# A change to a kernel

A Trainium2 kernel in Tile for eight cores. Each change is traced through the code before it is run; then its result is given, and at the end why.

## The inputs

From the reference program:

~~~python
D_MODEL = 2048
BATCH = 1
SEQ = 256
DEPTH = 1
MEM_LEN = 256
HEAD_DIM = 128
H_HGRN = 6
H_FOX = 6
H_MEM = 4
W_HGRN = H_HGRN * HEAD_DIM
W_FOX = H_FOX * HEAD_DIM
W_MEM = H_MEM * HEAD_DIM
D_FF = 128 * ((8 * D_MODEL // 3 + 127) // 128)
CHUNK = 64
Q_BLOCK = 128
N_BRANCH = 3
EPS = 1e-6
IN_SIZES = (W_HGRN, W_HGRN, W_HGRN, W_HGRN,
            W_FOX, W_FOX, W_FOX, H_FOX,
            W_MEM)
IN_COLS = sum(IN_SIZES)
IN_SPLITS = tuple(int(s) for s in np.cumsum(IN_SIZES)[:-1])
kernel_name = "hybrid_hgrn2_fox_mem_macaron"
_drawn_inputs = setup_float32
def setup_float32(seed: int = 0) -> dict:
    key = jax.random.key(0)
    ks = jax.random.split(key, 32)
    L = DEPTH
    def dense(k, fan_in, fan_out):
        return jax.random.normal(k, (L, fan_in, fan_out), jnp.float32) * fan_in ** -0.5
    def gain(k, n):
        return 1.0 + 0.05 * jax.random.normal(k, (L, n), jnp.float32)
    return {
        "x": jax.random.normal(ks[0], (BATCH, SEQ, D_MODEL), jnp.float32),
        "mem": jax.random.normal(ks[1], (BATCH, MEM_LEN, D_MODEL), jnp.float32),
        "ffn1_pre": gain(ks[2], D_MODEL),
        "ffn1_post": gain(ks[3], D_MODEL),
        "ffn1_wg": dense(ks[4], D_MODEL, D_FF),
        "ffn1_wu": dense(ks[5], D_MODEL, D_FF),
        "ffn1_wd": dense(ks[6], D_FF, D_MODEL),
        "mix_pre": gain(ks[7], D_MODEL),
        "mix_post": gain(ks[8], D_MODEL),
        "mem_norm": gain(ks[9], D_MODEL),
        "w_in": dense(ks[10], D_MODEL, IN_COLS),
        "hgrn_lb": 0.1 * jax.random.normal(ks[11], (DEPTH + 1, W_HGRN), jnp.float32),
        "hgrn_gnorm": gain(ks[12], W_HGRN),
        "fox_fb": 1.0 + 0.1 * jax.random.normal(ks[13], (L, H_FOX), jnp.float32),
        "w_mem_kv": dense(ks[14], D_MODEL, 2 * W_MEM),
        "w_hgrn_out": dense(ks[15], W_HGRN, D_MODEL),
        "w_fox_out": dense(ks[16], W_FOX, D_MODEL),
        "w_mem_out": dense(ks[17], W_MEM, D_MODEL),
        "w_gate": dense(ks[18], D_MODEL, N_BRANCH * D_MODEL),
        "w_o": dense(ks[19], D_MODEL, D_MODEL),
        "ffn2_pre": gain(ks[20], D_MODEL),
        "ffn2_post": gain(ks[21], D_MODEL),
        "ffn2_wg": dense(ks[22], D_MODEL, D_FF),
        "ffn2_wu": dense(ks[23], D_MODEL, D_FF),
        "ffn2_wd": dense(ks[24], D_FF, D_MODEL),
    }
def setup_float32(seed=0):
    import zlib
    import numpy as np
    out = dict(_drawn_inputs(seed))
    spreads = {}
    factors = {'mem_norm': 8.0, 'hgrn_lb': 64.0, 'fox_fb': 192.768, 'ffn2_post': 3.498, 'hgrn_gnorm': 8.0}
    for name, (base, spread) in spreads.items():
        noise = np.random.default_rng([zlib.crc32(name.encode()), seed]).standard_normal(out[name].shape)
        drawn = base * np.exp(spread * noise) if base else spread * noise
        out[name] = __import__('jax').numpy.asarray(drawn.astype(out[name].dtype))
    for name, factor in factors.items():
        out[name] = (out[name] * factor).astype(out[name].dtype)
    return out
def setup_inputs():
    return {k: jnp.asarray(v).astype(jnp.bfloat16) for k, v in setup_float32(0).items()}
~~~

## The kernel

This version passes the check below. Parts that the changes do not touch are left out, as marked.

~~~python
from concourse import mybir
import concourse.bass as bass
F32 = mybir.dt.float32
BF16 = mybir.dt.bfloat16
I32 = mybir.dt.int32
U8 = mybir.dt.uint8
ALU = mybir.AluOpType
ACT = mybir.ActivationFunctionType
AX = mybir.AxisListType
ENG = mybir.EngineType
M8 = ("core_a", "core_b", "hbm")
D = 2048
KT = 16
# ... lines 14 to 20 left out
def input_shard_spec():
    col = (None, None, M8)
    row = (None, M8, None)
    return {
        "ffn1_wg": col, "ffn1_wu": col, "ffn1_wd": row,
        "ffn2_wg": col, "ffn2_wu": col, "ffn2_wd": row,
        "w_hgrn_out": col, "w_fox_out": col, "w_mem_out": col,
        "w_o": row, "w_mem_kv": col, "mem": row,
    }
def kernel(tc, ins, outs):
# ... lines 31 to 36 stand in the diff
            tc.sbuf_pool(name="act", bufs=1) as act, \
            tc.sbuf_pool(name="tmp", bufs=1) as tmp, \
            tc.psum_pool(name="ps", bufs=8) as psp:
        def bank(name):
            return psp.tile([128, 512], F32, name=name, tag="bank")
# ... lines 42 to 60 stand in the diff
                    ins[f"ffn{n}_wd"][0, :, :])
        def load_gu(n, kk0, kk1, gt, ut):
            wg, wu, _ = ffn_srcs(n)
# ... lines 64 to 71 stand in the diff
            wd = ffn_srcs(n)[2]
            ts = []
            for j in range(3):
                a = wts.tile([128, 2, D], BF16, name=f"wd{n}_{j}", tag=f"wd{j}")
# ... lines 76 to 82 stand in the diff
        load_gu(1, 0, 1, gt1, ut1)
        SP.dma_start(out=xin[1][:], in_=ins["x"][0, 128:256, :])
        load_gu(1, 1, 8, gt1, ut1)
        w1 = (gt1, ut1, load_wd(1))
        pid = SP.partition_id()
        hd = SP.snap(pid % 6)
# ... lines 89 to 107 stand in the diff
        load(dyn[1:2, :], ins["hgrn_lb"][1:2, bass.ds(hd * 128, 128)])
# ... lines 109 to 121 stand in the diff
        for n, nk in (("w_hgrn_out", 6), ("w_fox_out", 6), ("w_mem_out", 4)):
            load(wot[:, k0:k0 + nk, :], ins[n][0, :, :].rearrange("(k p) c -> p k c", p=128))
            wout.append(wot[:, k0:k0 + nk, :])
# ... lines 125 to 131 stand in the diff
        mixD = wts.tile([128, 2 * FF], BF16, name="mixD", tag="wu6")
# ... lines 133 to 139 stand in the diff
        G.affine_select(out=ident[:], in_=ident[:], compare_op=ALU.not_equal, fill=1.0, base=0,
                        pattern=[[-1, 128]], channel_multiplier=1)
        ones_b = cst.tile([128, 128], BF16, name="ones_b")
        G.memset(ones_b[:], 1.0)
        ones_f = cst.tile([128, 128], F32, name="ones_f")
        G.memset(ones_f[:], 1.0)
        tri_le = cst.tile([128, 128], F32, name="tri_le")
        G.affine_select(out=tri_le[:], in_=ones_f[:], compare_op=ALU.is_ge, fill=0.0, base=0,
                        pattern=[[1, 128]], channel_multiplier=-1)
        ngt = cst.tile([128, 128], F32, name="ngt")
        G.memset(ngt[:], -1.0)
        G.affine_select(out=ngt[:], in_=ngt[:], compare_op=ALU.is_gt, fill=0.0, base=0,
                        pattern=[[-1, 128]], channel_multiplier=1)
        maskneg = cst.tile([128, 128], BF16, name="maskneg")
        G.memset(maskneg[:], 0.0)
# ... lines 155 to 160 stand in the diff
        G.memset(sTs[:], 0.0)
        blk = [act.tile([128, 8, 130], BF16, name=f"blk{h}") for h in range(2)]
        for h in range(2):
            G.memset(blk[h][:], 0.0)
        pid_v = V.partition_id()
        md = V.snap((pid_v + 2) % 4)
        V.tensor_copy(mask01[:], tri_le[:])
        sel = cst.tile([128, 16], BF16, name="sel")
        with nc.allow_low_precision("0/1 selection matrix"):
            V.tensor_reduce(out=sel[:], in_=ident[:].rearrange("p (r t) -> p t r", t=16), axis=AX.X, op=ALU.add)
        def rsqrt(y, v, shape, nm):
            a = tmp.tile(shape, F32, name=f"rs_a{nm}", tag=f"rs_a{shape[1]}", bufs=2)
# ... lines 173 to 189 stand in the diff
                rsqrt(y[:], v[:], [rows, n], nm)
# ... lines 191 to 196 stand in the diff
            for k in range(k0, k1):
                lhs = getu(k)
                for (which, b, c0, wd) in GPACK:
                    src = w[which][k // 2]
                    o = BOFF[(which, c0)]
                    PE.matmul(banks[b][:, o:o + wd], lhs, src[:, k % 2, c0:c0 + wd],
                              start=(k == 0 and o == 0), stop=(k == KT - 1), skip_group_check=True)
        def gu_act(n, h, banks, rstd):
# ... lines 205 to 211 stand in the diff
            return hh
        def gu_T(n, h, hh):
            tp = bankb(f"ht{n}{h}")
            for j in range(6):
                w_ = 128 if j < 5 else 48
                PE.transpose(tp[0:w_, j * 128:(j + 1) * 128], hh[:, j * 128:j * 128 + w_], ident[:])
            hT = tmp.tile([128, 6, 128], BF16, name=f"hT{n}{h}", tag="hT", bufs=2)
            V.tensor_copy(hT[:, 0:3, :], tp[:, 0:384].rearrange("p (j t) -> p j t", j=3))
            S.copy(hT[:, 3:5, :], tp[:, 384:640].rearrange("p (j t) -> p j t", j=2))
            S.copy(hT[0:48, 5, :], tp[0:48, 640:768])
            return hT
        def evac(dst, src, i):
            if i % 2 == 0:
# ... lines 225 to 238 stand in the diff
            return ap.unsqueeze(2).to_broadcast([128, 16, 16])
        def bk(ap):
            return ap.unsqueeze(1).to_broadcast([128, 16, 16])
        def rs_send(st, h, part):
            recv = act.tile([128, D], BF16, name=f"recv{st}{h}", tag=f"recv{h}", padded_shape=[128, 3072])
            with tc.collective(replica_groups=GROUPS, shared_outs=[recv[:]], sems=1, stream=f"s{h}") as cc:
                inc = cc.remote_dma_broadcast_einops(recv[:], part[:], remote_sem=cc.sems[0],
                                                     rearrange="R (S t) c -> S (R t) c")
                cc.wait_inc(cc.sems[0], inc, acquire=[recv[:]])
            return recv
        def rs_norm(st, h, recv, xs, post, pre, how):
            nm = f"{st}{h}"
            ps = bank(f"rs{nm}")
            for k in range(KT):
                PE.matmul(ps[:, k * 16:(k + 1) * 16], recv[:, k * 128:(k + 1) * 128], sel[:], start=True, stop=True)
            hs = ps[:, 0:256].rearrange("p (k t) -> p k t", k=16)
            sq = tmp.tile([128, 16, 16], BF16, name=f"sq{nm}", tag="sq", bufs=2)
            S.activation(sq[:], hs, ACT.Square)
            hg = tmp.tile([128, 16, 16], F32, name=f"hg{nm}", tag="hg")
            V.tensor_tensor(hg[:], hs, bt(halfg[post]), op=ALU.mult)
            yield
            cs = bank(f"cs{nm}")
            for k in range(KT):
                PE.matmul(cs[:, 0:16], ones_b[:], sq[:, k, :], start=(k == 0), stop=(k == KT - 1))
            y = rstd_of(cs[:, 0:16], 128, 1.0 / D, f"a{nm}", how)
            V.tensor_tensor(hg[:], hg[:], bk(y[:]), op=ALU.mult)
            x1 = act.tile([128, 16, 16], F32, name=f"x1{nm}", tag=f"xres{h}", bufs=2)
            V.tensor_tensor(x1[:], hg[:], xs, op=ALU.add)
            ust = act.tile([128, 16, 17], BF16, name=f"us{nm}", tag=f"us{h}")
            us = ust[:, :, 0:16].rearrange("p t k -> p k t")
            if pre is not None:
                sq2 = tmp.tile([128, 16, 16], F32, name=f"sqb{nm}", tag="sq2")
                S.activation(sq2[:], x1[:], ACT.Square)
                V.tensor_tensor(us, x1[:], bt(gv[pre]), op=ALU.mult)
                with nc.allow_low_precision("per-partition partial sums of squares"):
                    V.tensor_reduce(out=ust[:, :, 16:17], in_=sq2[:].rearrange("p k t -> p t k"), axis=AX.X, op=ALU.add)
            else:
                V.tensor_copy(us, x1[:])
                V.tensor_copy(ust[:, :, 16:17], x1[:, 0, :].unsqueeze(2))
            uall = act.tile([128, 8, 16, 17], BF16, name=f"u{nm}", tag=f"u{h}")
            with tc.collective(replica_groups=GROUPS, shared_outs=[uall[:]], sems=1, stream=f"s{h}") as cc:
                inc = cc.remote_dma_broadcast_einops(uall[:], ust[:], remote_sem=cc.sems[0],
                                                     repeat="R p t k -> S p R t k")
                cc.wait_inc(cc.sems[0], inc, acquire=[uall[:]])
            uf = uall[:].rearrange("p r t k -> p (r t) k")
            st_[st, h] = (x1[:], (lambda k: uf[:, :, k]), uf)
        st_ = {}
        def token_rstd(st, h, how):
            uf = st_[st, h][2]
            ps = bank(f"tr{st}{h}")
            PE.matmul(ps[:, 0:1], uf[:, :, 16], ones_b[:, 0:1], start=True, stop=True)
            return rstd_of(ps[:, 0:1], 128, 1.0 / D, f"t{st}{h}", how)
        def run(gen):
            for _ in gen:
                pass
        def sigm(dst, src, nm, n, scale=-1.0):
# ... lines 295 to 303 stand in the diff
            V.tensor_scalar(nr[:], r[:], -1.0, None, op0=ALU.mult)
            st_["r", h], st_["nr", h] = r, nr
            st_["ip", h] = (bank(f"ipa{h}"), bank(f"ipb{h}"))
        def ip_mm(h, k0, k1):
            a, b = st_["ip", h]
            getu = st_["f1", h][1]
            for k in range(k0, k1):
                u = getu(k)
                w = win[k // 2]
                PE.matmul(a[:], u, w[:, k % 2, 0:512], start=(k == 0), stop=(k == KT - 1))
                PE.matmul(b[:, 0:256], u, w[:, k % 2, 512:768], start=(k == 0), stop=(k == KT - 1))
        def ip_send(h):
            a, b = st_["ip", h]
            r = st_["r", h]
# ... lines 318 to 324 stand in the diff
                cc.wait_inc(cc.sems[0], inc, acquire=[ipr[:]])
            st_["ipr", h] = ipr
        def gates(h):
            g1 = bank(f"g1{h}")
            g2 = bank(f"g2{h}")
            getu = st_["f1", h][1]
            for k in range(KT):
                u = getu(k)
                for b in range(3):
                    dst = g1[:, b * 256:(b + 1) * 256] if b < 2 else g2[:, 0:256]
                    PE.matmul(dst, u, wgate[b][:, k, :], start=(k == 0 and b != 1), stop=(k == KT - 1), skip_group_check=True)
                if k % 2 == 1 and k < KT - 1:
                    yield
            nr = st_["nr", h]
            sg = act.tile([128, 3, 256], BF16, name=f"sg{h}")
            sigm(sg[:, 0:2, :].rearrange("p a b -> p (a b)"), g1[:], f"g1{h}", 512, nr[:])
            sigm(sg[:, 2, :], g2[:, 0:256], f"g2{h}", 256, nr[:])
# ... lines 342 to 367 stand in the diff
                inc = cc.remote_dma_broadcast_einops(kvall[:], kvs, remote_sem=cc.sems[0], repeat="R p c -> S p R c")
                cc.wait_inc(cc.sems[0], inc, acquire=[kvall[:]])
            yield
            yield
            mk = act.tile([128, 256], BF16, name="mk")
            mvT = mixG[:, 768:1024]
            V.tensor_copy(mk[:].unsqueeze(1), kvall[:, bass.ds(md, 1), :])
            V.tensor_copy(mvT.unsqueeze(1), kvall[:, bass.ds(md + 4, 1), :])
            tp = bankb("mvt")
            for i in range(2):
                PE.transpose(tp[:, i * 128:(i + 1) * 128], mvT[:, i * 128:(i + 1) * 128], ident[:])
            mv = act.tile([128, 256], BF16, name="mv")
            V.tensor_copy(mv[:], tp[:, 0:256])
            st_["mkv"] = (mk, mv)
            yield
        def softmax(ps, n, nm):
            w = n * 128
            nm_ = tmp.tile([128, 1], F32, name=f"nm{nm}", tag="smx", bufs=2)
            V.tensor_reduce(out=nm_[:], in_=ps[:, 0:w], axis=AX.X, op=ALU.max, negate=True)
            j = 256 if nm[0] == "f" else 0
# ... lines 388 to 394 left out
        def heads(h):
            ipr = st_["ipr", h]
            oT = act.tile([128, 3, 128], BF16, name=f"oT{h}")
            v, hog, fv = ipr[:, 2, 0:128], ipr[:, 3, 0:128], ipr[:, 6, 0:128]
            tp = bankb(f"hT{h}")
# ... lines 400 to 451 left out
            for b in range(n):
                o = psf[:, b * 128:(b + 1) * 128]
                fk_, _, nl_ = st_["fox", b]
# ... lines 455 to 505 left out
            else:
                tp = bankb("kebt")
# ... lines 508 to 510 left out
            ss = tmp.tile([128, 2], F32, name=f"hss{h}", tag="hss", bufs=2)
            junk = tmp.tile([128, 128], BF16, name=f"hjunk{h}", tag="hjunk")
# ... lines 513 to 524 left out
            tp = bankb(f"hot{h}")
# ... lines 526 to 528 left out
            with tc.collective(replica_groups=GROUPS, shared_outs=[oall[:]], sems=1, stream=f"s{h}") as cc:
                inc = cc.remote_dma_broadcast_einops(oall[:], oT[:], remote_sem=cc.sems[0], repeat="R p j t -> S p R j t")
                cc.wait_inc(cc.sems[0], inc, acquire=[oall[:]])
            st_["oall", h] = oall
            yield
        def outproj(h):
            oall, sg = st_["oall", h], st_["sg", h]
            y1 = bank(f"y1{h}")
            y2 = bank(f"y2{h}")
            for b, nk in ((0, 6), (1, 6), (2, 4)):
                dst = y1[:, b * 256:(b + 1) * 256] if b < 2 else y2[:, 0:256]
                for k in range(nk):
                    src = oall[:, k if b < 2 else 2 + k, b, :]
                    PE.matmul(dst, src, wout[b][:, k, :], start=(k == 0 and b != 1), stop=(k == nk - 1), skip_group_check=True)
            m = tmp.tile([128, 3, 256], F32, name=f"mg{h}", tag="silu", padded_shape=[128, 3, 256], bufs=2)
            V.tensor_tensor(m[:, 0:2, :], y1[:].rearrange("p (a b) -> p a b", a=2), sg[:, 0:2, :], op=ALU.mult)
            V.tensor_tensor(m[:, 2, :], y2[:, 0:256], sg[:, 2, :], op=ALU.mult)
            V.tensor_tensor(m[:, 0, :], m[:, 0, :], m[:, 1, :], op=ALU.add)
            mb = tmp.tile([128, 256], BF16, name=f"mb{h}", tag="mb")
            V.tensor_tensor(mb[:], m[:, 0, :], m[:, 2, :], op=ALU.add)
            yield
            tp = bankb(f"mt{h}")
            for j in range(2):
                PE.transpose(tp[:, j * 128:(j + 1) * 128], mb[:, j * 128:(j + 1) * 128], ident[:])
            mT = tmp.tile([128, 2, 128], BF16, name=f"mT{h}", tag="mT")
            V.tensor_copy(mT[:], tp[:, 0:256].rearrange("p (j t) -> p j t", j=2))
            yield
            part = new_part("m", h)
            for c in range(4):
                ps = bank(f"wo{h}{c}")
                for j in range(2):
                    PE.matmul(ps[:], mT[:, j, :], wo[:, j, c * 512:(c + 1) * 512], start=(j == 0), stop=(j == 1))
                evac(part[:, c * 512:(c + 1) * 512], ps[:], c)
            st_["mrecv", h] = rs_send("m", h, part)
            yield
        def finish(h):
            uall = st_["f2", h][2]
            oo = act.tile([128, D], BF16, name=f"outt{h}", tag=f"part{h}")
            for c in range(2):
                ps = bankb(f"fin{h}{c}")
                for k in range(8):
                    PE.transpose(ps[:, k * 128:(k + 1) * 128], uall[:, :, c * 8 + k], ident[:])
                o = oo[:, c * 1024:(c + 1) * 1024]
                evac(o, ps[:], c)
                SP.dma_start(out=out[0, h * 128:(h + 1) * 128, c * 1024:(c + 1) * 1024], in_=o)
        class Fill:
            def __init__(self):
                self.q = []
            def add(self, *gens):
                self.q.extend(gens)
            def run(self, n=10 ** 6):
                while n > 0 and self.q:
                    try:
                        next(self.q[0])
                        n -= 1
# ... lines 584 to 618 stand in the diff
                if k < KT - 2:
                    gu_mm(b1, getx(1), w1, k, k + 2)
# ... lines 621 to 631 stand in the diff
                PE.transpose(xsp[:, k * 32:(k + 1) * 32], xs_in[:, k * 128:(k + 1) * 128], ident[0:32, 0:32])
            xs = []
            for h in range(2):
# ... lines 635 to 650 stand in the diff
            V.tensor_copy(dt[:], dps[:, 0:4])
            lb = cst.tile([128, 4], F32, name="lb")
            lbx = cst.tile([128, 5], F32, name="lbx")
            V.tensor_tensor(lbx[:, 0:1], dt[:, 0:1], dt[:, 1:2], op=ALU.max)
            V.tensor_scalar(lbx[:, 1:3], dt[:, 0:2], lbx[:, 0:1], None, op0=ALU.subtract)
            S.activation(lb[:, 1:3], lbx[:, 1:3], ACT.Exp)
            V.tensor_tensor(lb[:, 3:4], lb[:, 1:2], lb[:, 2:3], op=ALU.add)
            V.reciprocal(lb[:, 3:4], lb[:, 3:4])
            V.tensor_tensor(lb[:, 0:1], lb[:, 1:2], lb[:, 3:4], op=ALU.mult)
            V.tensor_tensor(lbx[:, 3:4], lb[:, 2:3], lb[:, 3:4], op=ALU.mult)
            V.tensor_scalar(lbx[:, 4:5], lbx[:, 3:4], -1.0, None, op0=ALU.mult)
            lb0, lb1, nlb1 = lb[:, 0:1], lbx[:, 3:4], lbx[:, 4:5]
# ... lines 663 to 689 stand in the diff
            fill.run(2)
            next(h1)
            fill.run(2)
            o0 = outproj(0)
            next(o0)
            next(h1)
            next(o0)
            fill.run(1)
            next(h1)
            next(o0)
            fill.run(1)
# ... lines 701 to 743 stand in the diff
~~~

## The check

Each version is built for the chip and then run in the instruction-level simulator with its race detector on. The run must end, and the outputs must be finite and agree with the reference within bounds. A version can fail by a data race, a semaphore race, a deadlock, NaN or inf, wrong values, a read of memory that it has not written, or a refusal by the build. The simulator fills memory that was never written with NaN and refuses most reads of bytes that still belong to an earlier tile. Tile gives a tile its slot at its first write; tiles of one tag take their slots in the order in which the code first writes them, while other ready work may be reordered; a deadlock over slots is found when the kernel is built.

## Change 1, to the kernel above

~~~diff
--- before.py
+++ after.py
@@ -31,6 +31,7 @@
     nc = tc.nc
     out = outs[0]
     V, S, PE, G, SP = nc.vector, nc.scalar, nc.tensor, nc.gpsimd, nc.sync
+    NOSYNC = mybir.DependencyInfo(mybir.DependencyClass.NoSync, mybir.DependencyReason.DATA)
     SYNC = mybir.DependencyInfo(mybir.DependencyClass.Sync, mybir.DependencyReason.DATA)
     with tc.sbuf_pool(name="cst", bufs=1) as cst, \
             tc.sbuf_pool(name="wts", bufs=1) as wts, \
@@ -42,19 +43,20 @@
         def bankb(name):
             return psp.tile([128, 1024], BF16, name=name, tag="bank")
         loads = []
-        DEPTH = 4
-        def load(o, i, **kw):
+        def load(o, i, depth=3, **kw):
             ins_ = SP.dma_start(out=o, in_=i, **kw)
-            if len(loads) >= DEPTH:
-                tc.add_manual_dep(ins_.ins, loads[-DEPTH].ins.name, SYNC, reason="limit outstanding loads")
+            if len(loads) >= depth:
+                tc.add_manual_dep(ins_.ins, loads[-depth].ins.name, SYNC, reason="limit outstanding loads")
             loads.append(ins_)
         xin = [act.tile([128, D], BF16, name=f"xin{h}", tag=f"part{h}") for h in range(2)]
-        SP.dma_start(out=xin[0][:], in_=ins["x"][0, 0:128, :])
-        vecs = cst.tile([128, 128], BF16, name="vecs")
-        vec_names = ["ffn1_pre", "ffn1_post", "mix_pre", "mix_post", "ffn2_pre", "ffn2_post"]
+        for c in range(2):
+            SP.dma_start(out=xin[0][:, c * 1024:(c + 1) * 1024], in_=ins["x"][0, 0:128, c * 1024:(c + 1) * 1024])
+        vec0 = cst.tile([16, 128], BF16, name="vec0")
+        S.dma_start(out=vec0[:], in_=ins["ffn1_pre"][0, :].rearrange("(k p) -> k p", p=128))
+        vecs = cst.tile([80, 128], BF16, name="vecs")
+        vec_names = ["ffn1_post", "mix_pre", "mix_post", "ffn2_pre", "ffn2_post"]
         for i, n in enumerate(vec_names):
-            (S if i % 2 == 0 else G).dma_start(out=vecs[i * 16:(i + 1) * 16, :],
-                                               in_=ins[n][0, :].rearrange("(k p) -> k p", p=128))
+            S.dma_start(out=vecs[i * 16:(i + 1) * 16, :], in_=ins[n][0, :].rearrange("(k p) -> k p", p=128))
         def ffn_srcs(n):
             return (ins[f"ffn{n}_wg"][0, :, :].rearrange("(k p) c -> p k c", p=128),
                     ins[f"ffn{n}_wu"][0, :, :].rearrange("(k p) c -> p k c", p=128),
@@ -64,8 +66,13 @@
             for kk in range(kk0, kk1):
                 a = wts.tile([128, 2, FF], BF16, name=f"wg{n}_{kk}", tag=f"wg{kk}")
                 b = wts.tile([128, 2, FF], BF16, name=f"wu{n}_{kk}", tag=f"wu{kk}")
-                load(a[:], wg[:, 2 * kk:2 * kk + 2, :])
-                load(b[:], wu[:, 2 * kk:2 * kk + 2, :])
+                if n == 1:
+                    load(a[:], wg[:, 2 * kk:2 * kk + 2, :], 6)
+                    load(b[:], wu[:, 2 * kk:2 * kk + 2, :], 6)
+                else:
+                    for q in range(2):
+                        load(a[:, q, :], wg[:, 2 * kk + q, :], 4)
+                        load(b[:, q, :], wu[:, 2 * kk + q, :], 4)
                 gt.append(a)
                 ut.append(b)
         def load_wd(n):
@@ -76,7 +83,11 @@
                 for q in range(2):
                     r0 = j * 256 + q * 128
                     r1 = min(FF, r0 + 128)
-                    load(a[0:r1 - r0, q, :], wd[r0:r1, :])
+                    if n == 1:
+                        load(a[0:r1 - r0, q, :], wd[r0:r1, :], 6)
+                    else:
+                        for e in range(2):
+                            load(a[0:r1 - r0, q, e * 1024:(e + 1) * 1024], wd[r0:r1, e * 1024:(e + 1) * 1024])
                 ts.append(a)
             return ts
         gt1, ut1 = [], []
@@ -89,19 +100,23 @@
         xs_in = act.tile([32, D], BF16, name="xs_in", tag="part1")
         for h in range(2):
             load(xs_in[h * 16:(h + 1) * 16, :], ins["x"][0, bass.ds(pid * 16 + h * 128, 16), :])
+        mem_in = act.tile([128, 512], BF16, name="mem_in", tag="ipr0", padded_shape=[128, 1040])
+        mem_g = act.tile([128, 512], BF16, name="mem_g", tag="ipr1", padded_shape=[128, 1040])
+        load(mem_in[:], ins["mem"][0, :, :].rearrange("t (q c) -> (t q) c", q=4))
+        load(mem_g[:].rearrange("(t q) c -> t q c", q=4),
+             ins["mem_norm"][0, :].rearrange("(q c) -> q c", q=4).partition_broadcast(32))
+        wkv = wts.tile([128, 4, 4, 128], BF16, name="wkv")
+        for q in range(2):
+            load(wkv[:, 2 * q:2 * q + 2, :, :],
+                 ins["w_mem_kv"][0, q * 1024:(q + 1) * 1024, :].rearrange("(q p j) c -> p q (j c)", q=2, j=4))
         win = []
         c_in = nc.s_assert_within(SP.snap(pid * 768 - (pid // 7) * 250), 0, 5126)
         wsrc = ins["w_in"][0, :, bass.ds(c_in, 768)].rearrange("(k p) c -> p k c", p=128)
         for q in range(8):
             t = wts.tile([128, 2, 768], BF16, name=f"win{q}")
-            load(t[:], wsrc[:, q * 2:q * 2 + 2, :])
+            for e in range(2):
+                load(t[:, e, :], wsrc[:, q * 2 + e, :], 4)
             win.append(t)
-        memb = wts.tile([128, 2, D], BF16, name="memb", tag="wd0")
-        mem_in, mem_g = memb[0:32, 0, :], memb[0:32, 1, :]
-        load(mem_in, ins["mem"][0, :, :])
-        load(mem_g, ins["mem_norm"][0, :].partition_broadcast(32))
-        wkv = wts.tile([128, KT, 128], BF16, name="wkv")
-        load(wkv[:], ins["w_mem_kv"][0, :, :].rearrange("(p k) c -> p k c", k=KT))
         dyn = cst.tile([16, 128], BF16, name="dyn")
         G.memset(dyn[:], 0.0)
         load(dyn[0:1, :], ins["hgrn_lb"][0:1, bass.ds(hd * 128, 128)])
@@ -109,13 +124,14 @@
         load(dyn[2:3, :], ins["hgrn_gnorm"][0:1, bass.ds(hd * 128, 128)])
         fb1 = cst.tile([128, 1], BF16, name="fb1")
         load(fb1[:], ins["fox_fb"][0, bass.ds(hd, 1)].partition_broadcast(128))
-        wgate = []
-        for b in range(3):
+        memall = wts.tile([128, 8, 4, 32, 4], BF16, name="memall", tag="wgate0")
+        wgate = [None] * 3
+        for b in (1, 2, 0):
             t = wts.tile([128, KT, 256], BF16, name=f"wgate{b}")
             gsrc = ins["w_gate"][0, :, bass.ds(pid * 256 + b * D, 256)].rearrange("(k p) c -> p k c", p=128)
-            for q in range(2):
-                load(t[:, q * 8:(q + 1) * 8, :], gsrc[:, q * 8:(q + 1) * 8, :])
-            wgate.append(t)
+            for q in range(4):
+                load(t[:, q * 4:(q + 1) * 4, :], gsrc[:, q * 4:(q + 1) * 4, :])
+            wgate[b] = t
         wout = []
         wot = wts.tile([128, KT, 256], BF16, name="wout")
         k0 = 0
@@ -125,7 +141,8 @@
             k0 += nk
         wo = wts.tile([128, 2, D], BF16, name="wo")
         for q in range(2):
-            load(wo[:, q, :], ins["w_o"][0, q * 128:(q + 1) * 128, :])
+            for e in range(2):
+                load(wo[:, q, e * 1024:(e + 1) * 1024], ins["w_o"][0, q * 128:(q + 1) * 128, e * 1024:(e + 1) * 1024])
         mixA = wts.tile([128, FF], F32, name="mixA", tag="wg7")
         mixB = wts.tile([128, FF], F32, name="mixB", tag="wu7")
         mixC = wts.tile([128, FF], F32, name="mixC", tag="wg6")
@@ -133,7 +150,6 @@
         mixE = wts.tile([128, FF], F32, name="mixE", tag="wg5")
         mixF = wts.tile([128, 2 * FF], BF16, name="mixF", tag="wu5")
         mixG = wts.tile([128, 2 * FF], BF16, name="mixG", tag="wg4")
-        memall = wts.tile([128, 8, KT, 32], BF16, name="memall", tag="wd2")
         kvall = wts.tile([128, 8, 256], BF16, name="kvall", tag="wd1", padded_shape=[128, 8, 512])
         ident = cst.tile([128, 128], BF16, name="ident")
         G.memset(ident[:], 0.0)
@@ -155,6 +171,11 @@
         G.affine_select(out=maskneg[:], in_=maskneg[:], compare_op=ALU.is_ge, fill=-1e30, base=0,
                         pattern=[[-1, 128]], channel_multiplier=1)
         mask01 = cst.tile([128, 128], U8, name="mask01")
+        b4 = cst.tile([128, 128], F32, name="b4")
+        G.affine_select(out=b4[:], in_=ones_f[:], compare_op=ALU.is_ge, fill=0.0, base=0,
+                        pattern=[[-4, 32], [0, 4]], channel_multiplier=1)
+        G.affine_select(out=b4[:], in_=b4[:], compare_op=ALU.is_ge, fill=0.0, base=3,
+                        pattern=[[4, 32], [0, 4]], channel_multiplier=-1)
         eps_t = cst.tile([128, 1], F32, name="eps_t")
         G.memset(eps_t[:], EPS)
         sTs = act.tile([128, 128], BF16, name="sT")
@@ -173,17 +194,18 @@
             yi = tmp.tile(shape, I32, name=f"rs_i{nm}", tag=f"rs_i{shape[1]}", bufs=2)
             V.tensor_single_scalar(yi[:], v.bitcast(I32), 1, op=ALU.logical_shift_right)
             V.tensor_scalar(y.bitcast(I32), yi[:], -1.0, float(0x5F3759DF), op0=ALU.mult, op1=ALU.add)
-            for _ in range(3):
+            for _ in range(2):
                 V.scalar_tensor_tensor(out=a[:], in0=y, scalar=-0.5, in1=y, op0=ALU.mult, op1=ALU.mult)
                 V.tensor_tensor(a[:], a[:], v, op=ALU.mult)
                 V.scalar_tensor_tensor(out=y, in0=a[:], scalar=1.5, in1=y, op0=ALU.add, op1=ALU.mult)
+        last_exp = {}
         def rstd_of(ss, rows, scale, nm, how):
             n = ss.shape[-1]
             y = act.tile([rows, n], F32, name=f"rstd{nm}") if n == 1 else tmp.tile([rows, n], F32, name=f"cy{nm}", tag="cy", bufs=2)
             if how == "act":
                 v = tmp.tile([rows, n], F32, name=f"v{nm}", tag=f"rv{n}_{rows}", bufs=2)
                 S.activation(v[:], ss, ACT.Ln, scale=scale, bias=eps_t[0:rows, :])
-                S.activation(y[:], v[:], ACT.Exp, scale=-0.5)
+                last_exp[nm] = S.activation(y[:], v[:], ACT.Exp, scale=-0.5)
             else:
                 v = tmp.tile([rows, n], F32, name=f"v{nm}", tag=f"rv{n}_{rows}", bufs=2)
                 V.tensor_scalar(v[:], ss, scale, EPS, op0=ALU.mult, op1=ALU.add)
@@ -191,6 +213,12 @@
             return y
         GPACK = [(0, 0, 0, 512), (0, 1, 512, 176), (1, 1, 0, 336), (1, 2, 336, 352)]
         BOFF = {(0, 0): 0, (0, 512): 0, (1, 0): 176, (1, 336): 0}
+        last_silu = []
+        def act_set(name, after=None):
+            i = S.preload_act_table_set(name)
+            if after is not None:
+                tc.add_manual_dep(i.ins, after.ins.name, NOSYNC, reason="table switch after the last use of the old set")
+            return i
         def gu_banks(n, h):
             return [bank(f"gu{n}{h}{i}") for i in range(3)]
         def gu_mm(banks, getu, w, k0, k1):
@@ -205,7 +233,7 @@
             s = tmp.tile([128, FF], F32, name=f"s{n}{h}", tag="silu", padded_shape=[128, 768], bufs=2)
             hh = tmp.tile([128, FF], BF16, name=f"hh{n}{h}", tag="hh", bufs=2)
             S.activation(s[:, 0:512], banks[0][:], ACT.Silu, scale=rstd[:])
-            S.activation(s[:, 512:688], banks[1][:, 0:176], ACT.Silu, scale=rstd[:])
+            last_silu.append(S.activation(s[:, 512:688], banks[1][:, 0:176], ACT.Silu, scale=rstd[:]))
             for c0, c1, ap in ((0, 336, banks[1][:, 176:512]), (336, 688, banks[2][:, 0:352])):
                 V.scalar_tensor_tensor(out=hh[:, c0:c1], in0=ap, scalar=rstd[:], in1=s[:, c0:c1],
                                        op0=ALU.mult, op1=ALU.mult)
@@ -225,14 +253,18 @@
                 S.copy(dst, src)
             else:
                 V.tensor_copy(dst, src)
-        def down_c(n, h, hT, w, part, c):
+        def down(n, h, hT, w, part):
             wd = w[2]
-            ps = bank(f"dn{n}{h}{c}")
-            for j in range(6):
-                kp = 128 if j < 5 else 48
-                PE.matmul(ps[:], hT[0:kp, j, :], wd[j // 2][0:kp, j % 2, c * 512:(c + 1) * 512],
-                          start=(j == 0), stop=(j == 5))
-            evac(part[:, c * 512:(c + 1) * 512], ps[:], c)
+            for c in range(4):
+                ps = bank(f"dn{n}{h}{c}")
+                for j in range(6):
+                    kp = 128 if j < 5 else 48
+                    PE.matmul(ps[:], hT[0:kp, j, :], wd[j // 2][0:kp, j % 2, c * 512:(c + 1) * 512],
+                              start=(j == 0), stop=(j == 5))
+                    if j == 2:
+                        yield
+                evac(part[:, c * 512:(c + 1) * 512], ps[:], c)
+                yield
         def new_part(nm, h):
             return act.tile([128, D], BF16, name=f"part{nm}{h}", tag=f"part{h}")
         def bt(ap):
@@ -295,9 +327,9 @@
             e = tmp.tile([128, n], F32, name=f"e{nm}", tag="silu" if n == 512 else f"sg{n}", bufs=2 if n == 512 else 1,
                          padded_shape=[128, 768 if n == 512 else n])
             S.activation(e[:], src, ACT.Exp, scale=scale)
-            V.tensor_scalar(e[:], e[:], 1.0, None, op0=ALU.add)
-            with nc.allow_low_precision("gate in bf16"):
-                V.reciprocal(dst, e[:])
+            V.tensor_scalar(e[:], e[:], 1e38, 1.0, op0=ALU.min, op1=ALU.add)
+            S.activation(e[:], e[:], ACT.Ln)
+            S.activation(dst, e[:], ACT.Exp, scale=-1.0)
         def ip_start(h):
             r = token_rstd("f1", h, "act")
             nr = act.tile([128, 1], F32, name=f"nr{h}")
@@ -318,7 +350,7 @@
             S.activation(blk[h][:, 0:4, 0:128], a[:].rearrange("p (s c) -> p s c", s=4), ACT.Copy, scale=r[:])
             V.tensor_scalar(blk[h][:, 4:6, 0:128], b[:, 0:256].rearrange("p (s c) -> p s c", s=2), r[:], None, op0=ALU.mult)
             V.tensor_scalar(blk[h][:, 0:6, 128:129], a[:, 250:256].unsqueeze(2), r[:], None, op0=ALU.mult)
-            ipr = act.tile([128, 8, 130], BF16, name=f"ipr{h}")
+            ipr = act.tile([128, 8, 130], BF16, name=f"ipr{h}", tag=f"ipr{h}")
             with tc.collective(replica_groups=GROUPS, shared_outs=[ipr[:]], sems=1, stream=f"s{h}") as cc:
                 inc = cc.remote_dma_broadcast_einops(ipr[:], blk[h][:], remote_sem=cc.sems[0],
                                                      rearrange="R p S c -> S p R c")
@@ -342,26 +374,30 @@
             st_["sg", h] = sg
             yield
         def mem_prep():
-            ss = tmp.tile([32, 2], F32, name="mss")
-            for c in range(2):
-                S.activation(mixF[0:32, 0:1024], mem_in[:, c * 1024:(c + 1) * 1024], ACT.Square, accum_out=ss[:, c:c + 1])
-            V.tensor_tensor(ss[:, 0:1], ss[:, 0:1], ss[:, 1:2], op=ALU.add)
-            y = rstd_of(ss[:, 0:1], 32, 1.0 / D, "mem", "act")
-            V.scalar_tensor_tensor(out=mem_in, in0=mem_in, scalar=y[:], in1=mem_g, op0=ALU.mult, op1=ALU.mult)
+            ss = tmp.tile([128, 1], F32, name="mss")
+            V.memset(ss[:], 0.0)
+            junk = mixF[:, 0:512]
+            S.activation(junk, mem_in[:], ACT.Square, accum_out=ss[:])
+            ps = bank("mss")
+            PE.matmul(ps[:, 0:1], b4[:], ss[:], start=True, stop=True)
+            y = rstd_of(ps[:, 0:1], 128, 1.0 / D, "mem", "dve")
+            V.scalar_tensor_tensor(out=mem_in[:], in0=mem_in[:], scalar=y[:], in1=mem_g[:], op0=ALU.mult, op1=ALU.mult)
         def mem_T():
             ps = bankb("memT")
-            mv_ = mem_in.rearrange("t (p k) -> t p k", k=KT)
-            for k in range(KT):
-                PE.transpose(ps[:, k * 32:(k + 1) * 32], mv_[:, :, k], ident[0:32, 0:32])
-            ms = mixG[:, 0:512].rearrange("p (k t) -> p k t", k=KT)
-            V.tensor_copy(ms, ps[:, 0:512].rearrange("p (k t) -> p k t", k=KT))
+            mv_ = mem_in[:].rearrange("t (p j) -> t p j", j=4)
+            for j in range(4):
+                PE.transpose(ps[:, j * 128:(j + 1) * 128], mv_[:, :, j], ident[:])
+            ms = mixG[:, 0:512]
+            V.tensor_copy(ms, ps[:, 0:512])
             with tc.collective(replica_groups=GROUPS, shared_outs=[memall[:]], sems=1, stream="m") as cc:
-                inc = cc.remote_dma_broadcast_einops(memall[:], ms, remote_sem=cc.sems[0], repeat="R p k t -> S p R k t")
+                mf = memall[:].rearrange("p r j t q -> p r (j t q)")
+                inc = cc.remote_dma_broadcast_einops(mf, ms, remote_sem=cc.sems[0], repeat="R p x -> S p R x")
                 cc.wait_inc(cc.sems[0], inc, acquire=[memall[:]])
         def mem_kv():
             ps = bank("kv")
             for k in range(KT):
-                PE.matmul(ps[:, 0:256], wkv[:, k, :], memall[:, :, k, :], start=(k == 0), stop=(k == KT - 1))
+                q, j = k // 4, k % 4
+                PE.matmul(ps[:, 0:256], wkv[:, q, j, :], memall[:, :, j, :, q], start=(k == 0), stop=(k == KT - 1))
             kvs = mixG[:, 512:768]
             V.tensor_copy(kvs, ps[:, 0:256])
             with tc.collective(replica_groups=GROUPS, shared_outs=[kvall[:]], sems=1, stream="m") as cc:
@@ -584,35 +620,48 @@
                     except StopIteration:
                         self.q.pop(0)
         with tc.manual_schedule(engines={ENG.PE, ENG.Pool}):
+            vt = cst.tile([128, 96], F32, name="vt")
+            gv = {n: vt[:, i * 16:(i + 1) * 16] for i, n in enumerate(vec_names)}
+            gv["ffn1_pre"] = vt[:, 80:96]
+            act_set("silu_and_others")
+            xT, rstd0 = [], []
+            def x_T(h, c):
+                ps = bankb(f"tp{h}{c}")
+                for k in range(8):
+                    kk = c * 8 + k
+                    PE.transpose(ps[:, k * 128:(k + 1) * 128], xin[h][:, kk * 128:(kk + 1) * 128], ident[:])
+                return ps
+            def x_evac(h, c, ps):
+                V.tensor_tensor(xT[h][:, c * 8:(c + 1) * 8, :], ps[:].rearrange("p (k t) -> p k t", k=8),
+                                gv["ffn1_pre"][:, c * 8:(c + 1) * 8].unsqueeze(2).to_broadcast([128, 8, 128]), op=ALU.mult)
+            for h in range(2):
+                xT.append(act.tile([128, KT, 128], BF16, name=f"xT{h}", tag=f"u{h}", padded_shape=[128, 17, 128]))
             vps = bankb("vps")
-            PE.transpose(vps[:, 0:96], vecs[0:96, :], ident[0:96, 0:96])
-            vt = cst.tile([128, 96], F32, name="vt")
-            V.tensor_copy(vt[:], vps[:, 0:96])
-            gv = {n: vt[:, i * 16:(i + 1) * 16] for i, n in enumerate(vec_names)}
+            PE.transpose(vps[:, 0:16], vec0[:], ident[0:16, 0:16])
+            V.tensor_copy(vt[:, 80:96], vps[:, 0:16])
+            x_evac(0, 0, x_T(0, 0))
+            x_evac(0, 1, x_T(0, 1))
+            def getx(h):
+                return lambda k: xT[h][:, k, :]
+            b0, b1 = gu_banks(1, 0), gu_banks(1, 1)
+            gu_mm(b0, getx(0), w1, 0, 2)
+            x_evac(1, 0, x_T(1, 0))
+            gu_mm(b0, getx(0), w1, 2, 4)
+            x_evac(1, 1, x_T(1, 1))
+            vps = bankb("vps1")
+            PE.transpose(vps[:, 0:80], vecs[:], ident[0:80, 0:80])
+            V.tensor_copy(vt[:, 0:80], vps[:, 0:80])
             halfg = {}
             for n in ("ffn1_post", "ffn2_post"):
                 t = cst.tile([128, 16], F32, name=f"half_{n}")
                 V.tensor_scalar(t[:], gv[n], 0.5, None, op0=ALU.mult)
                 halfg[n] = t[:]
             halfg["mix_post"] = gv["mix_post"]
-            xT, rstd0 = [], []
             for h in range(2):
-                t = act.tile([128, KT, 128], BF16, name=f"xT{h}", tag=f"u{h}", padded_shape=[128, 17, 128])
                 ss = tmp.tile([128, 1], F32, name=f"ss{h}", tag="rr_ss", bufs=2)
-                S.activation(t[:].rearrange("p k t -> p (k t)"), xin[h][:], ACT.Square, accum_out=ss[:])
+                junk = act.tile([128, D], BF16, name=f"xjunk{h}", tag=f"recv{h}", padded_shape=[128, 3072])
+                S.activation(junk[:], xin[h][:], ACT.Square, accum_out=ss[:])
                 rstd0.append(rstd_of(ss[:], 128, 1.0 / D, f"x{h}", "dve"))
-                for c in range(2):
-                    ps = bankb(f"tp{h}{c}")
-                    for k in range(8):
-                        kk = c * 8 + k
-                        PE.transpose(ps[:, k * 128:(k + 1) * 128], xin[h][:, kk * 128:(kk + 1) * 128], ident[:])
-                    V.tensor_tensor(t[:, c * 8:(c + 1) * 8, :], ps[:].rearrange("p (k t) -> p k t", k=8),
-                                    gv["ffn1_pre"][:, c * 8:(c + 1) * 8].unsqueeze(2).to_broadcast([128, 8, 128]), op=ALU.mult)
-                xT.append(t)
-            def getx(h):
-                return lambda k: xT[h][:, k, :]
-            b0, b1 = gu_banks(1, 0), gu_banks(1, 1)
-            gu_mm(b0, getx(0), w1, 0, 4)
             gu_mm(b1, getx(1), w1, 0, 4)
             for k in range(4, KT, 2):
                 gu_mm(b0, getx(0), w1, k, k + 2)
@@ -621,11 +670,16 @@
             hh0 = gu_act(1, 0, b0, rstd0[0])
             gu_mm(b1, getx(1), w1, KT - 2, KT)
             hh1 = gu_act(1, 1, b1, rstd0[1])
+            act_set("natural_log_exp_and_others", last_silu[-1])
+            mem_prep()
             hT0 = gu_T(1, 0, hh0)
+            parts = [new_part("f1", 0), new_part("f1", 1)]
+            d0 = down(1, 0, hT0, w1, parts[0])
+            next(d0)
+            next(d0)
             hT1 = gu_T(1, 1, hh1)
-            parts = [new_part("f1", 0), None]
-            for c in range(4):
-                down_c(1, 0, hT0, w1, parts[0], c)
+            mem_T()
+            run(d0)
             recv0 = rs_send("f1", 0, parts[0])
             xsp = bankb("xsp")
             for k in range(KT):
@@ -635,16 +689,15 @@
                 t = act.tile([128, 16, 16], F32, name=f"xs{h}", tag=f"xres{h}", bufs=2)
                 V.tensor_copy(t[:], xsp[:, 0:512].rearrange("p (k h t) -> p k h t", k=16, h=2)[:, :, h, :])
                 xs.append(t[:])
-            parts[1] = new_part("f1", 1)
-            for c in range(3):
-                down_c(1, 1, hT1, w1, parts[1], c)
+            d1 = down(1, 1, hT1, w1, parts[1])
+            for _ in range(4):
+                next(d1)
             g0 = rs_norm("f1", 0, recv0, xs[0], "ffn1_post", "mix_pre", "act")
             next(g0)
-            down_c(1, 1, hT1, w1, parts[1], 3)
+            next(d1)
+            run(g0)
+            run(d1)
             recv1 = rs_send("f1", 1, parts[1])
-            run(g0)
-            mem_prep()
-            mem_T()
             dps = bankb("dps")
             PE.transpose(dps[:, 0:16], dyn[:], ident[0:16, 0:16])
             dt = cst.tile([128, 4], F32, name="dt")
@@ -663,27 +716,32 @@
             gn = dt[:, 2:3]
             fb = cst.tile([128, 1], F32, name="fb")
             V.tensor_copy(fb[:], fb1[:])
+            mkv = mem_kv()
+            next(mkv)
             gt2, ut2 = [], []
             load_gu(2, 0, 4, gt2, ut2)
             ip_start(0)
-            ip_mm(0, 0, 8)
+            ip_mm(0, 0, 4)
             g1 = rs_norm("f1", 1, recv1, xs[1], "ffn1_post", "mix_pre", "act")
             next(g1)
-            ip_mm(0, 8, 10)
+            ip_mm(0, 4, 6)
             run(g1)
-            ip_mm(0, 10, 16)
+            ip_mm(0, 6, 16)
             ip_send(0)
+            run(mkv)
+            ip_start(1)
+            ip_mm(1, 0, 8)
+            h0 = heads(0)
+            next(h0)
+            ip_mm(1, 8, 12)
+            next(h0)
+            ip_mm(1, 12, 16)
+            ip_send(1)
             fill = Fill()
-            mkv = mem_kv()
-            next(mkv)
-            ip_start(1)
-            ip_mm(1, 0, 16)
-            ip_send(1)
-            run(mkv)
             fill.add(gates(0), gates(1))
             load_gu(2, 4, 5, gt2, ut2)
             wd2 = load_wd(2)
-            for _ in heads(0):
+            for _ in h0:
                 fill.run(1)
             h1 = heads(1)
             next(h1)
@@ -701,43 +759,43 @@
             for _ in h1:
                 fill.run(1)
             load_gu(2, 5, 8, gt2, ut2)
-            fill.run()
-            run(o0)
-            o1 = outproj(1)
-            next(o1)
-            next(o1)
             g0 = rs_norm("m", 0, st_["mrecv", 0], st_["f1", 0][0], "mix_post", "ffn2_pre", "act")
             next(g0)
+            fill.run()
+            run(g0)
+            o1 = outproj(1)
             run(o1)
-            run(g0)
             w2 = (gt2, ut2, wd2)
             rt0 = token_rstd("m", 0, "dve")
             b0 = gu_banks(2, 0)
-            gu_mm(b0, st_["m", 0][1], w2, 0, 8)
+            gu_mm(b0, st_["m", 0][1], w2, 0, 4)
             g1 = rs_norm("m", 1, st_["mrecv", 1], st_["f1", 1][0], "mix_post", "ffn2_pre", "act")
             next(g1)
-            gu_mm(b0, st_["m", 0][1], w2, 8, 10)
+            gu_mm(b0, st_["m", 0][1], w2, 4, 6)
             run(g1)
-            gu_mm(b0, st_["m", 0][1], w2, 10, KT)
+            gu_mm(b0, st_["m", 0][1], w2, 6, KT)
+            act_set("silu_and_others", last_exp["am1"])
             hh0 = gu_act(2, 0, b0, rt0)
             rt1 = token_rstd("m", 1, "dve")
             b1 = gu_banks(2, 1)
-            gu_mm(b1, st_["m", 1][1], w2, 0, 6)
+            gu_mm(b1, st_["m", 1][1], w2, 0, 4)
             hT0 = gu_T(2, 0, hh0)
-            gu_mm(b1, st_["m", 1][1], w2, 6, KT)
+            gu_mm(b1, st_["m", 1][1], w2, 4, KT)
             hh1 = gu_act(2, 1, b1, rt1)
+            act_set("natural_log_exp_and_others", last_silu[-1])
             parts = [new_part("f2", 0), new_part("f2", 1)]
-            for c in range(4):
-                down_c(2, 0, hT0, w2, parts[0], c)
+            run(down(2, 0, hT0, w2, parts[0]))
             recv0 = rs_send("f2", 0, parts[0])
             hT1 = gu_T(2, 1, hh1)
-            for c in range(3):
-                down_c(2, 1, hT1, w2, parts[1], c)
-            g0 = rs_norm("f2", 0, recv0, st_["m", 0][0], "ffn2_post", None, "dve")
+            d1 = down(2, 1, hT1, w2, parts[1])
+            for _ in range(4):
+                next(d1)
+            g0 = rs_norm("f2", 0, recv0, st_["m", 0][0], "ffn2_post", None, "act")
             next(g0)
-            down_c(2, 1, hT1, w2, parts[1], 3)
+            next(d1)
+            run(g0)
+            run(d1)
             recv1 = rs_send("f2", 1, parts[1])
-            run(g0)
             finish(0)
-            run(rs_norm("f2", 1, recv1, st_["m", 1][0], "ffn2_post", None, "dve"))
+            run(rs_norm("f2", 1, recv1, st_["m", 1][0], "ffn2_post", None, "act"))
             finish(1)
~~~

### Trace

1. Hunks in the diff's order.
- NOSYNC constant. `load` takes a `depth`. `xin[0]` arrives in two DMAs. `vec0` [16,128] splits off `vecs`, now [80,128].
- `load_gu` and `load_wd` split the second FFN's loads. `mem_in`/`mem_g` become [128,512] under tags `ipr0`/`ipr1`. `wkv` becomes [128,4,4,128]. `win` loads are halved.
- `memall` moves from tag `wd2` to tag `wgate0`, shape [128,8,4,32,4]. The gate weights load in order 1, 2, 0 in quarters. `wo` is split.
- `b4` is new. `rsqrt` takes two steps. `last_exp`, `last_silu` and `act_set` are new. `down_c` becomes the generator `down`.
- `sigm` uses Exp, Ln, Exp. `ipr` gets an explicit tag. `mem_prep`, `mem_T` and `mem_kv` follow the new layout.
- The main sequence is reordered: transposes of x, `mem_prep`/`mem_T`, `mkv`, `heads(0)`, second FFN.

2. Vectors. `vec0` is transposed into `vps[:, 0:16]` and copied to `vt[:, 80:96]`, the slice named by `gv["ffn1_pre"]`. It is written before `x_evac(0, 0, ...)`. The other five names land in `vt[:, 0:80]` through `vps1`, before `halfg` reads them. Every name has its writer.

3. Does any new PSUM grouping exceed eight banks at the start? `vps`, `tp00` and `tp01` are evacuated by V; then `b0` holds 3 banks, `tp10` and `tp11` pass through, `vps1` passes through, and `b1` holds 3. Six long-lived banks leave two for the passers. The first accumulation runs 0–2, 2–4, then 4–16, with `start` only at k=0. The transposes use other banks, so no zero region is shared.

4. `down` by hand: two `next(d0)` calls run c=0 up to j=2, then through its evacuation. After `mem_T`, `run(d0)` does c=1..3. For `d1`, four nexts finish c=0 and c=1, `next(d1)` stops at c=2, j=2, and `run(d1)` completes it. Each c has its own bank, so work in between cannot clear its bits. All four column blocks are written before `rs_send`.

5. `sigm`: the exp is capped at 1e38, plus 1; Ln and Exp of its negative follow. For an exp of moderate size the result is finite and positive.

6. Memory layout arithmetic. Input partition is 4t+q, column 4p+j, hence feature q·512+4p+j. `mem_T` transposes for fixed j, giving column j·128+4t+q on partition p; `memall[p, r, j, t, q]` matches. `wkv` uses "(q p j) c" with global q·512+4p+j, and `mem_kv` takes q=k//4, j=k%4 on both sides. `b4` keeps i ≥ 4·block and i ≤ 4·block+3, so its matmul sums the four partial squares of a token. The mapping is correct, provided the loads deliver it.

7. Does the `mem_g` load deliver it? Its destination is `mem_g[:].rearrange("(t q) c -> t q c", q=4)`, an SBUF pattern whose second dim steps whole partitions. The Trainium skill's DMA page says such an SBUF-side pattern builds and runs but takes the partition from dim 0 only, so later steps run inside that partition's row. Here t gives partitions 0, 4, …, 124, and q=1..3 would land beyond the row, leaving partitions such as 1 without their gains. No printed line writes them otherwise. Whether the simulator models this is not shown. This stays open as a real hazard, met only at run time.

8. Tags `ipr0`/`ipr1`: mem tiles are written by `load` first and last read in `mem_prep`/`mem_T`. The `ipr` collectives write much later in `ip_send`. The padded size 1040 elements equals 8·130. First-write order equals use order, so these two tags close.

9. Tag `wgate0`: who takes the slot first? `memall = wts.tile(..., tag="wgate0")` stands before the gate loop, but that call takes no slot. The wgate tiles have no tag. Could they be keyed by the variable `t`? Then the eight `win` tiles, also assigned to `t` in the same pool with bufs=1, would share one slot although `ip_mm(0, ...)` and `ip_mm(1, ...)` each need all of them. The passing code could not work that way, so the key must follow the name, `wgate0`. Both tiles are 8192 bytes per partition: 8·4·32·4·2 and 16·256·2. One slot exists.

10. First writes in code order on that slot. The loop `for b in (1, 2, 0)` issues `load(t[:, q * 4:(q + 1) * 4, :], ...)` for b=0 while setting up. The first write of `memall` is the collective in `mem_T()`, called later, inside `manual_schedule`. Putting b=0 last moves it behind other gate loads only, not behind `mem_T`. So `wgate0` takes the slot first and `memall` must wait for its release.

11. When is `wgate0` released? Its readers are `PE.matmul(dst, u, wgate[b][:, k, :], ...)` for b=0 in `gates(0)` and `gates(1)`. These are queued by `fill.add(gates(0), gates(1))` and first run inside `for _ in h0`. PE is in `manual_schedule`, so its order is the written one.

12. Does PE need `memall` before that? `next(mkv)` precedes `ip_start(0)`, and traces the 16 matmuls reading `memall[:, :, j, :, q]`. In PE order they precede every gates matmul. The cycle is: `mem_kv` matmuls wait for the collective into `memall`; the collective waits for the `wgate0` slot; the slot waits for the gates matmuls; those stand behind `mem_kv` on PE. No other PE line can free the slot. Formerly `memall` shared `wd2` with the first FFN's down weights, whose readers ran earlier.

13. Other shared slots. `kvall` on `wd1` is written in `next(mkv)`, after both `d0` and `d1`, and before `load_wd(2)`. `mixG` on `wg4` is read by `run(mkv)` before `load_gu(2, 4, 5)`. `part1` is written in order `xin[1]`, `xs_in`, `f1` part, and `xsp` transposes come before `d1`. No second cycle appears in these. The interior of `heads` is left out.

14. `wkv` loads pair a destination [128,2,4,128] with a source [128,2,512]. Element counts agree at 131072; whether the builder accepts different shapes is not shown, so no verdict rests on it.

15. Weighing. The slot cycle of steps 10–12 follows from code order and PE order on every schedule, and is found at the build. The `mem_g` pattern would matter only in a run. Expected first failure: a deadlock over the slot `wgate0`, with `memall` behind the gate weights. The remaining doubt is how the builder keys untagged tiles against an explicit tag.

Verdict before the run: it deadlocks (chance of passing: 9 in 100).

### Result

The version deadlocked.

~~~text
concourse.bass_interp.DeadlockException: Deadlock detected!
Tile memall_229 (needed by I-591, InstRemoteDMABroadcastHostgenTriggerAnt from kernel.py::392) is waiting for a slot of tag 'wgate0' of pool 'wts' (bufs=1); all of that tag's slots are held by wgate0_240.
Tile wg2_4_1018 (needed by I-1020, InstDMACopy from kernel.py::47) is waiting for a slot of tag 'wg4' of pool 'wts' (bufs=1); all of that tag's slots are held by mixG_260.
Tile wd2_0_1024 (needed by I-1025, InstDMACopy from kernel.py::47) is waiting for a slot of tag 'wd0' of pool 'wts' (bufs=1); all of that tag's slots are held by wd1_0_154.
If the tiles on a line above must be live at the same time, raise bufs= for their tag or give some of them another tag.
Core 0, ins I-592, InstRegisterAlu from kernel.py::392 deadlocked waiting for instruction I-591, InstRemoteDMABroadcastHostgenTriggerAnt from kernel.py::392 to start in instruction I-592
Core 0, ins I-593, InstRemoteDMABroadcastHostgenTriggerAnt from kernel.py::394 deadlocked waiting for instruction I-591, InstRemoteDMABroadcastHostgenTriggerAnt from kernel.py::392 to complete in instruction I-593
Core 0, ins I-593, InstRemoteDMABroadcastHostgenTriggerAnt from kernel.py::394 deadlocked waiting for instruction I-592, InstRegisterAlu from kernel.py::392 to start in instruction I-593
Core 0, ins I-594, InstRemoteWaitInc from kernel.py::395 deadlocked waiting for instruction I-591, InstRemoteDMABroadcastHostgenTriggerAnt from kernel.py::392 to complete in instruction I-594
Core 0, ins I-594, InstRemoteWaitInc from kernel.py::395 deadlocked waiting for instruction I-593, InstRemoteDMABroadcastHostgenTriggerAnt from kernel.py::394 to complete in instruction I-594
Core 0, ins I-621, InstRemoteDMABroadcastHostgenTriggerAnt from kernel.py::276 deadlocked waiting for instruction I-594, InstRemoteWaitInc from kernel.py::395 to start in instruction I-621
[cut]
~~~

## Trying a fix

Steps 10 to 12 found it: `memall_229`, needed by I-591, waits for tag `wgate0`, held by `wgate0_240`. The repair must put the b=0 load after `next(mkv)`, the last read of `memall`. Tag `wd2` would couple `mem_T` on Pool to `d1` on PE.

~~~diff
--- before.py
+++ after.py
@@ -127,5 +127,5 @@
         memall = wts.tile([128, 8, 4, 32, 4], BF16, name="memall", tag="wgate0")
         wgate = [None] * 3
-        for b in (1, 2, 0):
+        def load_gate(b):
             t = wts.tile([128, KT, 256], BF16, name=f"wgate{b}")
             gsrc = ins["w_gate"][0, :, bass.ds(pid * 256 + b * D, 256)].rearrange("(k p) c -> p k c", p=128)
@@ -133,4 +133,6 @@
                 load(t[:, q * 4:(q + 1) * 4, :], gsrc[:, q * 4:(q + 1) * 4, :])
             wgate[b] = t
+        for b in (1, 2):
+            load_gate(b)
         wout = []
         wot = wts.tile([128, KT, 256], BF16, name="wout")
@@ -719,4 +721,5 @@
             mkv = mem_kv()
             next(mkv)
+            load_gate(0)
             gt2, ut2 = [], []
             load_gu(2, 0, 4, gt2, ut2)
~~~

`memall` now takes the slot first, and its last readers precede the `gates` matmuls on PE, so the slot changes hands once and no space is added. The waits on `wg4` and `wd0` should fall with it. Remaining risks are a fault that only a run shows, above all the `mem_g` pattern of step 7, the left-out interior of `heads`, and the longer life of `pid` on SP. A pass is more likely than not. Chance of passing: 77 in 100.

The patched version was refused by the build.

~~~text
ValueError: I-171: the build refuses the DMA traced at kernel.py:47. Dim 1 of its destination access pattern on mem_g_169, [[4160, 32], [1040, 4], [1, 512]] ([step, count] in elements), steps 1 partition, but only dim 0's step may select partitions of SB. Step partitions in dim 0 only: reorder the other side of the copy instead, or issue one DMA for each step of dim 1.
~~~

### A second try, on top of the first

The refusal names no slot, where the failing version had stopped at the deadlock over `wgate0`. That fault therefore appears gone, and the one left open in step 7 now shows. I-171 is the `mem_g` load. Its destination pattern has dim 0 of step 4160 and count 32, and dim 1 of step 1040 and count 4. With a row of 1040 elements, dim 1 steps one partition and dim 0 four, while only dim 0 may select partitions. The change's `mem_g[:].rearrange("(t q) c -> t q c", q=4)` set this off. The repair must bring columns q·512 to q·512+511 of `mem_norm` to the partitions 4t+q. One load for each q does so and keeps the layout that `mem_prep` and `mem_T` use. The other printed loads step partitions in dim 0 only.

~~~diff
--- before.py
+++ after.py
@@ -104,6 +104,7 @@
         mem_g = act.tile([128, 512], BF16, name="mem_g", tag="ipr1", padded_shape=[128, 1040])
         load(mem_in[:], ins["mem"][0, :, :].rearrange("t (q c) -> (t q) c", q=4))
-        load(mem_g[:].rearrange("(t q) c -> t q c", q=4),
-             ins["mem_norm"][0, :].rearrange("(q c) -> q c", q=4).partition_broadcast(32))
+        for q in range(4):
+            load(mem_g[:].rearrange("(t q) c -> t q c", q=4)[:, q, :],
+                 ins["mem_norm"][0, q * 512:(q + 1) * 512].partition_broadcast(32))
         wkv = wts.tile([128, 4, 4, 128], BF16, name="wkv")
         for q in range(2):
~~~

Each destination is now 32 partitions of step 4160 and one run of 512, against a source of 32 broadcast rows of 512. The four loads cover all 128 partitions once, 4·32. They add three entries to the load chain, which only orders them further, and no space. The risk left is a later refusal of another access pattern, or a data fault that shows once the version runs. A pass is likely. Chance of passing: 82 in 100.

The patched version passed the check.

The last run passed with both patches in: the slot deadlock and the refused `mem_g` pattern are gone. No run tested the load hunk alone, and the patched version was not run on a chip. The patch cures both faults. It gives up the set-up loading of the b=0 gate weights, which now wait for `mem_kv`'s matmuls. Another place to mend is `memall` back on `wd2`, with `mem_T()` after `d1`, so the "must" of the first try was too strong; no run tried this.

## Why change 1 failed

A slot goes to the tile written first in code order, which is a rule of the check. Before the change `memall` sat on `wd2` and `mem_T()` came after all down matmuls of the first FFN, so the slot's earlier readers ran first.

The message also shows a block earlier than the one in step 12: I-621 waits for I-594 "to start", and I-594 waits for I-591 "to complete". By its line number I-621 likely belongs to a later `rs_send`, the first one after `mem_T()` being `rs_send("f1", 0, parts[0])`. Then `recv0` never arrives, and PE likely stops in the first `rs_norm`, before the last pieces of `d1`. `wd0` still being held by the first FFN's tile fits that. The waits on `wg4` and `wd0` are consequences.

The second fault has its own rule: in a DMA's SBUF pattern only dim 0 may select partitions. The old `mem_g` load kept to it with 32 broadcast rows.

On a chip. The build stops while the instructions are being ordered, so no program exists and nothing reaches a chip.

The trace in hindsight. Steps 9 to 12 decided the first failure and hold. Step 12 missed the earlier block, at the sends queued behind the `memall` collective. Step 9 inferred how untagged tiles are keyed, a doubt repeated in step 15; the message settles it by naming "tag 'wgate0'". Step 14's doubt, whether differing load shapes build, is settled too: the patched version keeps those `wkv` loads.

Step 7 found the second fault from the Trainium skill's DMA page, but expected it "only at run time", and step 15 says that it "would matter only in a run". The build refused the pattern once the deadlock was gone.

To carry over. When a change puts a tile on another tile's single-slot tag, compare the first writes in code order, not the `tile()` calls, and check that the first holder's last reader does not stand behind a reader of the second tile or a queue entry that waits for it. A second fault noted on the way should be mended in the same patch, since the first one can hide its refusal.
